# A change to a kernel

A Trainium2 kernel in raw Bass. Each change is traced through the code before it is run; then its result is given, and at the end why.

## The inputs

From the reference program:

~~~python
D_MODEL = 2048
BATCH = 1
SEQ = 256
DEPTH = 1
N_MEM = 256
EPS = 1e-6
CONV_WIDTH = D_MODEL
CONV_K = 31
GLA_HEADS = 4
GLA_DK = D_MODEL // 2
GLA_DV = D_MODEL
GLA_DKH = GLA_DK // GLA_HEADS
GLA_DVH = GLA_DV // GLA_HEADS
GLA_RANK = 16
GLA_TAU = 16.0
CHUNK = 64
MEM_HEADS = 4
MEM_HD = 128
MEM_WIDTH = MEM_HEADS * MEM_HD
N_BRANCH = 3
SPLIT_SIZES = [
    CONV_WIDTH,
    CONV_WIDTH,
    CONV_WIDTH,
    GLA_DK,
    GLA_DK,
    GLA_DV,
    GLA_DV,
    GLA_RANK,
    MEM_WIDTH,
    MEM_WIDTH,
    N_BRANCH * D_MODEL,
]
SPLITS = [int(s) for s in np.cumsum(SPLIT_SIZES)[:-1]]
D_IN = int(sum(SPLIT_SIZES))
_first_inputs = first_inputs
_narrow_inputs = first_inputs
N_HEADS = 16
HEAD_DIM = 128
N_KV_HEADS = 4
KV_REP = N_HEADS // N_KV_HEADS
D_ATTN = N_HEADS * HEAD_DIM
D_KV = N_KV_HEADS * HEAD_DIM
IDX_HEADS = 8
IDX_DIM = 64
TOPK_MAX = 256
Q_BLOCK = 128
SGU_CHUNK = 128
SGU_GROUPS = 16
D_SGU = D_MODEL
SGU_GROUP_DIM = D_SGU // SGU_GROUPS
D_FF = 4 * D_MODEL
def setup_inputs(seed=0):
    out = dict(first_inputs(seed))
    for name, value in second_inputs(seed + 1).items():
        if name != "x":
            out[name + "_2"] = value
    for name, value in third_inputs(seed + 2).items():
        if name != "x":
            out[name + "_3"] = value
    return out
def setup_inputs(seed=0):
    import zlib
    import numpy as np
    out = dict(_drawn_inputs(seed))
    spreads = {}
    factors = {}
    for name, (base, spread) in spreads.items():
        noise = np.random.default_rng([zlib.crc32(name.encode()), seed]).standard_normal(out[name].shape)
        drawn = base * np.exp(spread * noise) if base else spread * noise
        out[name] = __import__('jax').numpy.asarray(drawn.astype(out[name].dtype))
    for name, factor in factors.items():
        out[name] = (out[name] * factor).astype(out[name].dtype)
    return out
~~~

## The kernel

This version passes the check below. Parts that the changes do not touch are left out, as marked.

~~~python
from contextlib import ExitStack
import numpy as np
import concourse.bass as bass
from concourse import mybir
F32 = mybir.dt.float32
F32R = mybir.dt.float32r
ACT = mybir.ActivationFunctionType
ALU = mybir.AluOpType
AX = mybir.AxisListType
P = 128
T = 256
TT = T // P
# ... lines 13 to 16 left out
MEM_HEADS = 4
# ... lines 18 to 63 left out
def build(nc, ins, out, blocks):
    plan = stream_plan(blocks)
    units = [(name, u, kc, cols) for name, n, kc, cols in plan for u in range(n)]
    with ExitStack() as ctx:
# ... lines 68 to 111 left out
        class Tables:
            def __init__(s):
                s.at = tables_at
# ... lines 115 to 117 left out
        class stage:
            def __init__(s):
                s.programs = {}
# ... lines 121 to 198 left out
        def unit_work(eng, quarter, g0, i2, j, epilogue, split, late):
# ... lines 200 to 205 left out
            if not late:
# ... lines 207 to 209 left out
            if late:
                epilogue(i2, j)
            split(i2, j)
        def all_units(eng, quarter, g0, n, epilogue, split, late):
            other = g0 + n >= len(units) or units[g0 + n][2:] != units[g0][2:]
            looped = n - 2 if other else n
            if looped >= 4:
                assert n % 2 == 0
                with eng.Fori(0, looped // 2, 1) as i:
                    for j in range(2):
                        unit_work(eng, quarter, g0, 2 * i, j, epilogue, split, late)
            else:
                looped = 0
            for u in range(looped, n):
                unit_work(eng, quarter, g0, u - u % 2, u % 2, epilogue, split, late)
# ... lines 225 to 261 left out
        class Prod:
            def __init__(s, name, rhs, kind, dst=None, src=None, bias=None, scale=1.0, natural=False, at=0, after=False, rows=P, step=2, split=None, needs_loads=False, sums=None, also=None, before=None, gain=None, feeds=None):
                s.g0 = st.unit
                assert units[s.g0][:2] == (name, 0), (units[s.g0], name)
                s.n = [x[1] for x in plan if x[0] == name][0]
                st.unit += s.n
                s.rhs, s.kind, s.dst, s.src, s.bias, s.scale, s.natural, s.at = rhs, kind, dst, src, bias, scale, natural, at
                s.after, s.rows, s.step = after, rows, step
                s.before = before
                s.also = also
                s.feeds = feeds
                s.written = None
                s.late = units[s.g0][2] < DC
                s.gain = gain
                s.split, s.needs_loads = split, needs_loads
                s.act0, s.mid0 = st.gated, st.mids
                s.split0 = st.splits
                s.fresh = by_quarter(*st.split_by[after if type(after) is str else "last"]) if after else None
                if feeds and len(feeds[2]) == 2:
                    st.gains.append(feeds[2])
                if split or feeds:
                    st.splits += s.n
                    st.split_by[name] = st.split_by["last"] = (st.splits, s.n)
                s.sums, s.sq0, s.added0 = sums, norm_base[0], st.added
                if sums is not None:
                    st.added += s.n + 1
                    norm_base[0] += s.n
                    norm_base[1] += 1
                if kind not in ACT_ONLY + DVE_ONLY:
                    st.gated += s.n
                if kind in ("silu_mul", "gate_add", "mul_add", "relu2"):
                    st.mids += s.n
# ... lines 294 to 336 left out
            def act(s, act):
                all_units(act, round_weights, s.g0, s.n, lambda i2, j: s.act_epilogue(act, i2, j), lambda i2, j: s.act_split(act, i2, j), s.late)
# ... lines 339 to 342 left out
            def part(s, quarter, epilogue, eng, u, part):
                g = s.g0 + u
                if part == 3 and not s.late:
# ... lines 346 to 350 left out
                if part == 3 and s.late:
# ... lines 352 to 416 left out
                    for c in range(2):
                        o = s.dst[:, bass.ds(2 * i2 + (2 * j + c + s.at), 1), :].rearrange("p a t -> p (a t)")
                        a = nc.scalar.activation(o, ps[:, c, :], ACT.Sigmoid if s.kind == "sig" else ACT.Identity,
                                                 bias=vec(s.bias[0], 2 * i2 + (2 * j + c + s.bias[1])) if s.bias else 0.0)
                    a.then_inc(bank_free, 1)
                    return
                if s.also is not None:
                    nc.scalar.activation(s.chunks(s.also, i2, j), s.chunks(s.also, i2, j), ACT.Sigmoid)
                act.wait_ge(bank_free, i2 + (s.g0 + j + 1))
                if s.kind in ("gate_set", "gate_add") and s.bias:
                    for c in range(2):
                        a = nc.scalar.activation(tmp[slot][:, c, :], ps[:, c, :], ACT.Sigmoid,
                                                 bias=vec(s.bias[0], 2 * i2 + (2 * j + c + s.bias[1])))
                else:
                    f = {"sig_mul": ACT.Sigmoid, "silu": ACT.Sigmoid, "silu_mul": ACT.Sigmoid, "gate_set": ACT.Sigmoid, "gate_add": ACT.Sigmoid, "relu2": ACT.Relu}[s.kind]
                    a = nc.scalar.activation(tmp[slot][:, :, :], ps, f)
                a.then_inc(act_ready, 1)
            def dve(s, dve):
                if s.feeds and len(s.feeds[2]) == 2:
                    g, h = (vecs[:, VEC_AT[x]:VEC_AT[x] + DC] for x in s.feeds[2])
                    nc.vector.tensor_tensor(small[:, 0:DC], g, h, ALU.mult).then_inc(gains_in, 1)
                    dve.wait_ge(gains_in, st.gains.index(s.feeds[2]) + 1)
                if s.sums is not None:
                    if s.gain:
                        g = vecs[:, VEC_AT[s.gain]:VEC_AT[s.gain] + DC]
                        nc.vector.tensor_tensor(small[:, 40:40 + DC], g, g, ALU.mult)
                        nc.vector.memset(stat[:, 2:4, :], 0.0)
                    nc.vector.memset(stat[:, 0:2, :], 0.0).then_inc(squares_added, 1)
                if s.kind not in ACT_ONLY:
                    dve.wait_ge(bank_free, s.g0 + 2)
                all_units(dve, rest_of_weights, s.g0, s.n, lambda i2, j: s.dve_epilogue(dve, i2, j), lambda i2, j: s.dve_split(dve, i2, j), s.late)
            def dve_epilogue(s, dve, i2, j):
                if s.kind in ACT_ONLY:
                    return
                slot, ps, d = s.views(i2, j)
                dve.wait_ge(bank_free, i2 + (s.g0 + j + 2))
                if s.kind == "scaled":
                    dve.wait_ge(quarters_done, 4 * i2 + (4 * (s.g0 + j) + 4))
                    nc.vector.scalar_tensor_tensor(out=d, in0=ps, scalar=s.scale, in1=by_token(2), op0=ALU.mult, op1=ALU.mult).then_inc(bank_free, 1)
                    return
                if s.kind == "resid":
                    dve.wait_ge(quarters_done, 4 * i2 + (4 * (s.g0 + j) + 4))
                    nc.vector.tensor_tensor(d, ps, d, ALU.add).then_inc(bank_free, 1)
                    return
                if s.kind == "bias_mul":
                    dve.wait_ge(quarters_done, 4 * i2 + (4 * (s.g0 + j) + 4))
                    for c in range(2):
                        o = s.dst[:, bass.ds(2 * i2 + (2 * j + c), 1), :].rearrange("p a t -> p (a t)")
                        a = nc.vector.scalar_tensor_tensor(out=o, in0=ps[:, c, :], scalar=vec(s.bias, 2 * i2 + (2 * j + c)) if s.bias else 0.0,
                                                           in1=o, op0=ALU.add, op1=ALU.mult)
                    a.then_inc(bank_free, 1)
                    return
                if s.kind == "mul_add":
                    dve.wait_ge(quarters_done, 4 * i2 + (4 * (s.g0 + j) + 4))
                    nc.vector.tensor_tensor(tmp2[slot][:, :, :], ps, s.src[:, bass.ds(2 * i2 + 2 * j, 2), :], ALU.mult).then_inc(dve_mid, 1)
                    dve.wait_ge(dve_mid, i2 + (s.mid0 + j + 1))
                    nc.vector.tensor_tensor(d, tmp2[slot][:, :, :], d, ALU.add).then_inc(bank_free, 1)
                    return
                if s.written:
                    dve.wait_ge(s.written, 2 * (i2 + j) + 2)
                dve.wait_ge(act_ready, i2 + (s.act0 + j + 1))
                t = tmp[slot][:, :, :]
                if s.kind == "sig_mul":
                    last = nc.vector.tensor_tensor(d, t, d, ALU.mult)
                elif s.kind == "silu":
                    last = nc.vector.tensor_tensor(d, ps, t, ALU.mult)
                elif s.kind == "relu2":
                    nc.vector.tensor_tensor(tmp2[slot][:, :, :], t, t, ALU.mult).then_inc(dve_mid, 1)
                    dve.wait_ge(dve_mid, i2 + (s.mid0 + j + 1))
                    last = nc.vector.tensor_tensor(d, tmp2[slot][:, :, :], by_token(2), ALU.mult)
                elif s.kind == "gate_set":
                    last = nc.vector.tensor_tensor(d, t, s.src[:, bass.ds(2 * i2 + 2 * j, 2), :], ALU.mult)
                else:
                    if s.kind == "silu_mul":
                        a = nc.vector.tensor_tensor(tmp2[slot][:, :, :], ps, t, ALU.mult)
                    else:
                        a = nc.vector.tensor_tensor(tmp2[slot][:, :, :], t, s.src[:, bass.ds(2 * i2 + 2 * j, 2), :], ALU.mult)
                    a.then_inc(dve_mid, 1)
                    dve.wait_ge(dve_mid, i2 + (s.mid0 + j + 1))
                    last = nc.vector.tensor_tensor(d, tmp2[slot][:, :, :], d,
# ... lines 497 to 511 stand in the diff
                    p.sp(sp)
                if late:
                    sp.wait_ge(*s.loads_after)
                for src, dst in s.loads:
                    sp.dma_start(dst, ins[src] if type(src) is str else src).then_inc(s.loaded, 16)
                for p in s.prods[late:]:
                    p.sp(sp)
                if s.loads:
                    sp.wait_ge(s.loaded, 16 * len(s.loads))
            def pe(s, pe):
                if s.ahead:
                    s.ahead[0].pe_unit(pe, s.ahead[1])
                for p in s.prods:
                    p.pe(pe)
            def act(s, act):
                if s.pre:
                    s.pre.act(act)
                if s.ahead:
                    s.ahead[0].act_unit(act, s.ahead[1])
                for p in s.prods:
                    p.act(act)
            def dve(s, dve):
                if s.pre:
                    s.pre.dve(dve)
                if s.dve_pre:
                    s.dve_pre(dve)
                if s.ahead:
                    s.ahead[0].dve_unit(dve, s.ahead[1])
                if s.dve_body:
                    s.dve_body(dve, s.prods)
                    return
                for p in s.prods:
                    if p.needs_loads:
                        dve.wait_ge(s.loaded, 16 * len(s.loads))
                    if p.before:
                        dve.wait_ge(bank_free, p.g0 + 2)
                        p.before(dve)
                    p.dve(dve)
        def products(*args, **kw):
            run = Run(*args, **kw)
            with stage() as block:
                @block.sync
                def _(sp):
                    run.sp(sp)
                @block.tensor
                def _(pe):
                    run.pe(pe)
                @block.scalar
                def _(act):
                    run.act(act)
                @block.vector
                def _(dve):
                    run.dve(dve)
            return run
        class Split:
            def __init__(s, groups, make, raw, hi, lo):
                s.groups, s.make, s.raw, s.hi, s.lo = groups, make, raw, hi, lo
                s.made0, s.split0 = st.made, st.splits
                st.made += groups
                st.splits += groups
                st.split_by["last"] = (st.splits, groups)
            def act(s, act):
                for q in range(s.groups):
                    act.wait_ge(split_in, s.made0 + q + 1)
                    nc.scalar.activation(s.hi(q), s.raw(q), ACT.Copy).then_inc(split_hi, 1)
            def dve(s, dve):
                s.make(dve, 0).then_inc(split_in, 1)
                for q in range(s.groups):
                    if q + 1 < s.groups:
                        s.make(dve, q + 1).then_inc(split_in, 1)
                    dve.wait_ge(split_hi, s.split0 + q + 1)
                    nc.vector.tensor_tensor(s.lo(q), s.raw(q), s.hi(q).bitcast(F32), ALU.subtract).then_inc(split_done, 1)
        def G(*a, **k):
            return (a, k)
        nstage = [0]
        def stage_sems(*names):
            nstage[0] += 1
            return [sem(f"s{nstage[0]}_{n}") for n in names]
        def linker(eng, chain):
            count = [0]
            def link(x):
                count[0] += 1
                x.then_inc(chain, 1)
                eng.wait_ge(chain, count[0])
            return link
# ... lines 597 to 742 left out
        def first_product(lead, then, gain, src, split, sums, factors, opening=None, mid=None, loads=(), dve_body=None):
# ... lines 744 to 752 left out
            run = Run(*then, loads=loads, dve_body=dve_body)
# ... lines 754 to 758 left out
            with stage() as block:
                @block.sync
                def _(sp):
# ... lines 762 to 769 left out
                    for src_in, dst_in in loads:
# ... lines 771 to 807 left out
                def _(dve):
# ... lines 809 to 845 left out
                    if dve_body:
                        dve_body(dve, run.prods)
# ... lines 848 to 851 left out
            return (run.loaded if loads else None), (spilled if mid else None)
        class Opening:
            def __init__(s, x, squares, split, gain):
                s.x, s.squares, s.split, s.gain = x, squares, split, gain
                s.x_in = stage_sems(*[f"x_in{q}" for q in range(4)])
                s.vecs_in, s.consts = stage_sems("vecs_in", "consts_in")
                st.splits += 4
                st.split_by["last"] = (st.splits, 4)
                norm_base[0] += 4
# ... lines 861 to 923 left out
        def attention(nh, qk, v, o, pbuf, ptbuf, mask=None, causal=False, side=(), gate=None, split=None, quarters=None, act_first=None, dve_between=None, loads=None, table=None):
            (qk_done, mx_done, exp_done, p_done, chain, tr_done, trc_done, o_done, oc_done) = stage_sems(
                "qk_done", "mx_done", "exp_done", "p_done", "dve_chain", "tr_done", "trc_done", "o_done", "oc_done")
# ... lines 927 to 939 left out
            with stage() as block:
                @block.sync
                def _(sp):
                    for n, p in enumerate(side):
                        if n and loads:
                            loads(sp, qk_done)
                        p.sp(sp)
                @block.tensor
                def _(pe):
# ... lines 949 to 959 left out
                    for h in range(nh):
# ... lines 961 to 973 left out
                        if h:
                            pe.wait_ge(oc_done, h)
# ... lines 976 to 979 left out
                        mm.then_inc(o_done, 1)
                @block.vector
                def _(dve):
# ... lines 983 to 1010 left out
                    def output(h):
                        dve.wait_ge(o_done, h + 1)
                        if gate is None:
                            nc.vector.tensor_copy(o(h), psa[:, 3, 0:T]).then_inc(oc_done, 1)
                        else:
                            nc.vector.tensor_tensor(o(h), psa[:, 3, 0:T], gate[2](h), ALU.mult).then_inc(oc_done, 1)
# ... lines 1017 to 1039 left out
                def _(act):
# ... lines 1041 to 1049 left out
                    def rounded(h):
                        act.wait_ge(oc_done, h + 1)
# ... lines 1052 to 1058 left out
                    for h in range(nh):
# ... lines 1060 to 1066 left out
                        if h >= 2:
                            act.wait_ge(o_done, h - 1)
# ... lines 1069 to 1075 left out
            return side, qk_done, o_done, oc_done
        S = arena
# ... lines 1078 to 1082 left out
            if st.unit == 0:
                opening = Opening(S[0], S[7], (arena_r[4], arena_r[8]), gain)
                first = G(name, pair(4, 8), "scaled", after=True, **lead)
                return first_product(first, then[1:], gain, S[0], split, None, lambda c: vcol(gain, c), opening=opening, **kw)
            src, gain1, feeds, sums = state["left"]
            spill = nc.dram_tensor(f"residual_{gain}", (P, DC, T), F32, kind="Internal").ap()
            state["x"] = spill
            first = G(name, pair(*feeds), "scaled", after=True, **lead)
            return first_product(first, then[1:], gain, src, split, sums, lambda c: small[:, c:c + 1], mid=(spill, S[8], gain1), **kw)
        def block_1(own):
            sb = own.sb
            masks = sb("level_masks", [P, 8, P])
            stt = sb("gla_scores", [P, 2, T])
            alpha_t, wal2 = S[4][0:16, 8, :], S[4][0:16, 12:16, :].rearrange("p c t -> p (c t)")
            U, CV = S[3], S[5]
            (conv_step,) = stage_sems("conv_step")
            K31 = 31
            def taps(dve, group, a, b):
                def ch(buf, cc, lo, hi):
                    return buf[:, bass.ds(4 * group + cc, 1), lo:hi].rearrange("p a t -> p (a t)")
                for n in range(a, b):
                    lag, cc = n // 4, n % 4
                    w = vecs[:, bass.ds(group * (4 * K31) + (VEC_AT["dw_w"] + cc * K31 + K31 - 1 - lag), 1)]
                    if lag == 0:
                        x = nc.vector.tensor_scalar(ch(CV, cc, 0, T), ch(U, cc, 0, T), w, vec("dw_b", 4 * group + cc), ALU.mult, ALU.add)
                    else:
                        dve.wait_ge(conv_step, group * (4 * K31) + (4 * (lag - 1) + cc + 1))
                        x = nc.vector.scalar_tensor_tensor(out=ch(CV, cc, lag, T), in0=ch(U, cc, 0, T - lag), scalar=w,
                                                           in1=ch(CV, cc, lag, T), op0=ALU.mult, op1=ALU.add)
                    x.then_inc(conv_step, 1)
            def first_taps(dve, prods):
                (conv_b,) = prods
                dve.wait_ge(bank_free, conv_b.g0 + 2)
                for u in range(2):
                    conv_b.dve_unit(dve, u)
                dve.wait_ge(bank_free, conv_b.g0 + 2 + 2)
                n = 4 * (conv_b.n - 2)
                for u in range(2, conv_b.n):
                    for part in range(4):
                        conv_b.dve_part(dve, u, part)
                        i = 4 * (u - 2) + part
                        taps(dve, 0, i * 4 * K31 // n, (i + 1) * 4 * K31 // n)
            def other_taps(dve, prods):
                g0, rounds = prods[0].g0, DC // 4 - 1
                dve.wait_ge(bank_free, g0 + 2)
                n = 4 * sum(p.n for p in prods) // rounds
                with dve.Fori(0, rounds, 1) as r:
                    for i in range(n):
                        rest_of_weights(dve, (n // 4) * r, g0 + (i + 2) // 4, (i + 2) % 4)
                        taps(dve, r + 1, i * 4 * K31 // n, (i + 1) * 4 * K31 // n)
            enter("ln_in_g", (G("conv_a", H, "copy", dst=U), G("conv_b", H, "sig_mul", dst=U)), dve_body=first_taps)
            QK, V = S[6], S[7]
            Vn = V[:, :, :].rearrange("p c t -> p (c t)").rearrange("p (t n) -> p t n", t=TT)
            tables = products(G("gla_q", H, "copy", dst=QK, scale=1.0 / 16, step=4), G("gla_k", H, "copy", dst=QK, at=2, step=4),
                              G("gla_v", H, "copy", dst=Vn, natural=True), G("gate0", H, "sig", dst=Y, bias=("b_gate", 0)), dve_body=other_taps,
                              loads=(("level_masks", masks[:, :, :]), ("w_alpha2", wal2)))
            quarter = lambda buf: (lambda q: buf[:, 4 * q:4 * q + 4, :])
            gated = Split(4, lambda dve, q: nc.vector.tensor_tensor(quarter(CV)(q), quarter(CV)(q), quarter(U)(q), ALU.mult),
                          quarter(CV), quarter(arena_r[8]), quarter(arena_r[5]))
            summed = stage_sems("z_done", "z_abs", "z_log", "decays_in")
            layer_norm_silu(CV, "conv_ln_g", "conv_ln_b", S[8], G("conv_z", H, "silu", dst=U), U, gated, lambda q: (conv_step, 4 * K31 * (q + 1)),
                            (G("alpha", H, "copy_small", dst=alpha_t), G("conv_out", pair(8, 5), "bias_mul", after=True, dst=Y, bias="b_conv_out")),
                            lambda alpha: log_decays(alpha, alpha_t, wal2, tables, *summed))
            o_used, top_done = gated_linear_attention(QK, Vn, masks, stt, tables, summed[3])
            O = QK
            M, MH, MQ, MV = S[4], pair(7, 4), S[6], S[5]
            gla_output(O, CV, M, o_used, top_done)
            MVn = MV[:, 0:4, :].rearrange("p c t -> p (c t)").rearrange("p (t n) -> p t n", t=TT)
            products(G("gate2a", H, "sig", dst=Tm, bias=("b_gate", 32)),
                     G("mem_k", MH, "copy", after=True, dst=MQ), G("mem_v", MH, "copy", dst=MVn, natural=True),
                     G("mem_q", H, "copy", dst=MQ, at=4, scale=float(128 ** -0.5)))
            def mem_qk(h, ps):
                for t in range(TT):
                    mm = nc.tensor.matmul(ps[:, t * T:(t + 1) * T], MQ[:, 4 + h, t * P:(t + 1) * P], MQ[:, h, :], start=True, stop=True)
                return mm
            PB = S[8][:, 0:4, :].rearrange("p (b t) s -> p b t s", b=2)
            PT = S[8][:, 4:8, :].rearrange("p (b t) s -> p b t s", b=2)
            _, _, o_done, oc_done = attention(MEM_HEADS, mem_qk, lambda h, s: MVn[:, s, h * P:(h + 1) * P], lambda h: MQ[:, 8 + h, :], PB, PT,
                                        side=(G("gate2b", H, "sig", dst=Tm, at=8, bias=("b_gate", 40)),))
            X = S[5]
# ... lines 1163 to 1169 stand in the diff
            def z_pe(pe):
                pe.wait_ge(tables.loaded, 32)
                pe.wait_ge(bank_free, alpha.g0 + 3)
                for c in range(8):
                    mm = nc.tensor.matmul(psa[:, c // 2, (c % 2) * T:(c % 2 + 1) * T], wal2[:, c * P:(c + 1) * P],
                                          alpha_t, start=True, stop=True)
                mm.then_inc(z_done, 1)
            def z_act(act, n):
                if n == 11:
                    act.wait_ge(z_abs, 9)
                    nc.scalar.activation(LA[:, 0:8, :], LA[:, 0:8, :], ACT.Exp).then_inc(z_log, 1)
                if n == 13:
                    act.wait_ge(z_log, 1)
                    nc.scalar.activation(LA[:, 8:16, :], LA[:, 0:8, :], ACT.Ln, bias=1.0).then_inc(z_log, 1)
            def z_dve(dve, n):
                v = nc.vector
                if 4 <= n < 8:
                    if n == 4:
                        dve.wait_ge(z_done, 1)
                    for c in (2 * n - 8, 2 * n - 7):
                        v.tensor_scalar(B[:, c, :], psa[:, c // 2, (c % 2) * T:(c % 2 + 1) * T], vcol("b_alpha", c), None, ALU.add).then_inc(z_abs, 1)
                if n == 9:
                    dve.wait_ge(z_abs, 8)
                    v.scalar_tensor_tensor(out=LA[:, 0:8, :], in0=B[:, 0:8, :], scalar=-1.0, in1=B[:, 0:8, :], op0=ALU.mult, op1=ALU.min).then_inc(z_abs, 1)
                if n == 11:
                    dve.wait_ge(z_abs, 9)
                    v.tensor_scalar(B[:, 0:8, :], B[:, 0:8, :], 0.0, 1.0 / 16, ALU.min, ALU.mult).then_inc(z_abs, 1)
                if n == 16:
                    dve.wait_ge(z_abs, 10)
                    dve.wait_ge(z_log, 2)
                    v.scalar_tensor_tensor(out=LA[:, 0:8, :], in0=LA[:, 8:16, :], scalar=-1.0 / 16, in1=B[:, 0:8, :], op0=ALU.mult, op1=ALU.add).then_inc(z_abs, 1)
                if 18 <= n < 26:
                    c = n - 18
                    if c == 0:
                        dve.wait_ge(z_abs, 11)
                    v.tensor_tensor_scan(B[:, c, :], LA[:, c, :], LA[:, c, :], 0.0, ALU.add, ALU.bypass).then_inc(decays_in, 1)
            return z_pe, z_act, z_dve
        def gla_output(O, CV, M, o_used, top_done):
            b_sq, b_sums, b_in, b_root, _, _ = norm_base
            gla_z = Prod("gla_z", H, "silu_mul", dst=CV, split=(arena_r[8], arena_r[5]), also=Tm)
            state["gla_z"] = gla_z
            gla_out = Prod("gla_out", pair(8, 5), "mul_add", after=True, dst=Y, src=Tm)
            mem = make_split(M, M, DC, "mem_ln_g", (arena_r[7], arena_r[4]))
            mem_in, folds = stage_sems("mem_in", "squares_folded")
            squares, mem_squares = S[8], S[6]
            n = 4
            mean = psa[:, 0:2, :].rearrange("p b (k t) -> p (b k) t", k=2)
            with stage() as block:
                @block.sync
                def _(sp):
                    gla_z.sp(sp)
                    sp.wait_ge(o_used, 16)
                    sp.dma_start(M[:, :, :], ins["mem_t"]).then_inc(mem_in, 16)
                    gla_out.sp(sp)
                @block.scalar
                def _(act):
                    act.wait_ge(top_done, GLA_HEADS)
                    for h in range(GLA_HEADS):
                        act.wait_ge(o_used, 4 * h + 4)
                        nc.scalar.activation(squares[:, 4 * h:4 * h + 4, :], O[:, 4 * h:4 * h + 4, :], ACT.Square).then_inc(sq_ready, 1)
                        if h < 2:
                            gla_z.act_part(act, 0, h)
                    gla_z.act_part(act, 0, 2)
                    gla_z.act_part(act, 0, 3)
                    root(act, b_in + 1, stat[:, 0:4, :])
                    for u in range(1, gla_z.n):
                        gla_z.act_part(act, u, 0)
                        gla_z.act_part(act, u, 1)
                        gla_z.act_split(act, u - 1 - (u - 1) % 2, (u - 1) % 2)
                        gla_z.act_part(act, u, 2)
                        gla_z.act_part(act, u, 3)
                    gla_z.act_split(act, gla_z.n - 2, 1)
                    for u in range(gla_out.n):
                        for part in range(4):
                            gla_out.act_part(act, u, part)
                            if u == 1:
                                act.wait_ge(mem_in, 16)
                                nc.scalar.activation(mem_squares[:, 4 * part:4 * part + 4, :], M[:, 4 * part:4 * part + 4, :], ACT.Square).then_inc(sq_ready, 1)
                            if u == 3 and part == 0:
                                root(act, b_in + 2)
# ... lines 1250 to 1337 left out
        def gated_linear_attention(QK, Vn, masks, stt, tables, decays_in):
# ... lines 1339 to 1341 left out
            diff_ready, exp_ready, links, top_done, ops_ready, levels_done, scores_ready, o_done, o_used = stage_sems(
                "diff_ready", "exp_ready", "dve_links", "top_done", "ops_ready", "levels_done", "scores_ready", "o_done", "o_used")
# ... lines 1344 to 1348 left out
            with stage() as block:
# ... lines 1350 to 1353 left out
                def _(dve):
# ... lines 1355 to 1382 left out
                    def output(h, c):
                        dve.wait_ge(o_done, 4 * h + c + 1)
# ... lines 1385 to 1460 left out
                def _(pe):
# ... lines 1462 to 1465 left out
                    for h in range(GLA_HEADS):
# ... lines 1467 to 1491 left out
                        for c in range(4):
# ... lines 1493 to 1496 left out
                            nc.tensor.matmul(bank[:, P:T], Vn[:, 1, col:col + P], stt[:, 1, P:T], start=False, stop=True).then_inc(o_done, 1)
# ... lines 1498 to 1506 left out
        def rwkv(own):
# ... lines 1508 to 1515 left out
            tables, spilled = enter("g_pre_3", (G("rwkv_rk", H, "copy", dst=RK), G("rwkv_v", H, "copy", dst=VD),
                     G("rwkv_da", H, "copy", dst=AA, at=12, rows=96)),
                     loads=(("head_ones", blk[:, :]), ("rwkv_w2", S[7][0:96, :, :]), ("chunk_masks", masks64[:, :, :, :]),
# ... lines 1519 to 1649 left out
        def rwkv_scan(own, scan, RK, VD, LW, AA, scan_masks, stored, tables):
            sb = own.sb
            early, late = [[S[7], 0], [S[8], 0]], [[S[6], 0]]
# ... lines 1653 to 1668 left out
            for d in range(2):
# ... lines 1670 to 1681 left out
                q.M1 = carve(late, 512).rearrange("p (c k n) -> p c k n", c=NCH, k=2)
                q.M2 = carve(late, 512).rearrange("p (c k n) -> p c k n", c=NCH, k=2)
                q.SQ1 = two(carve(late, 512))
                q.B = [by(carve(late, 256)) for _ in range(2)]
# ... lines 1686 to 1942 left out
            with stage() as block:
# ... lines 1944 to 1996 left out
                def _(dve):
                    for it in range(NC8):
                        ahead = it + 1 < NC8
                        for n, (name, _, a) in enumerate(STEPS):
# ... lines 2001 to 2010 left out
                            if name == "gram" and ahead:
# ... lines 2012 to 2014 left out
                            if name in ("d8", "b8") and ahead:
                                keys(dve, it + 1, 0 if name == "d8" else 1)
                            if name in ("cz", "tt") and ahead:
# ... lines 2018 to 2207 left out
        def mla(own):
# ... lines 2209 to 2244 left out
            products(G("mla_q_rope", QL, "copy", after=True, dst=RO, scale=scale), G("mla_q_nope", QL, "copy", dst=QN, scale=scale),
                     G("mla_k_nope", KL, "copy", dst=QN, at=8), G("mla_v", KL, "copy", dst=VN, natural=True), dve_body=rotated, sp_first=table_in)
# ... lines 2247 to 2254 left out
            PB = S[4][:, 0:4, :].rearrange("p (b t) s -> p b t s", b=2)
            PT = S[4][:, 4:8, :].rearrange("p (b t) s -> p b t s", b=2)
            (gate_mla,), _, o_done, _ = attention(8, qk, lambda h, s: VN[:, s, h * P:(h + 1) * P], lambda h: OA[:, h, :], PB, PT,
                      side=(G("gate_mla", H, "sig", dst=S[7]),), quarters=28, split=(arena_r[2], arena_r[3]),
                      gate=([S[k][:, 8:12, :] for k in (4, 3)], [S[k][:, 12:16, :] for k in (4, 3)], lambda h: S[4 - h % 2][:, 8 + h // 2, :]))
            ending = products(G("br_mla", pair(2, 3), "mul_add", after=True, dst=S[8], src=S[7], split=(arena_r[5], arena_r[8])),
                              G("w_out_3", pair(5, 8), "copy", after=True, dst=Tm, sums=S[4]), loads=((state["x"], S[6][:, :, :]),),
                              loads_after=(o_done, 8), ahead=(gate_mla, 7))
# ... lines 2263 to 2329 left out
        def sparse_attention(own, tri):
# ... lines 2331 to 2339 left out
            tables, spilled = enter("norm1_g_2", (G("sa_q", H, "copy", dst=Q, scale=float(128 ** -0.5)), G("sa_k", H, "copy", dst=KI),
                     G("sa_v", H, "copy", dst=VN, natural=True), G("sa_qi", H, "copy", dst=KI, at=4),
                     G("sa_ki", H, "copy_small", dst=KI[0:72, 9, :])),
                     loads=(("bucket_onehot", onehot), ("rel_bias", rel[:, :]), ("exchange", exch[:, :]),
# ... lines 2344 to 2461 left out
            PB = S[8][:, 0:4, :].rearrange("p (b t) s -> p b t s", b=2)
            PT = S[8][:, 4:8, :].rearrange("p (b t) s -> p b t s", b=2)
# ... lines 2464 to 2534 left out
            def loads(sp, qk_done):
# ... lines 2536 to 2538 left out
            (_, gate_a), qk_done, o_done, oc_done = attention(
                NH, qk, lambda h, s: VN[:, s, (h // (NH // NKV)) * P:(h // (NH // NKV) + 1) * P], lambda h: Q[:, h, :], PB, PT, mask=MK, causal=True,
                side=(G("sgu_v", H, "copy_groups", natural=True, dst=VS), G("gate_a", H, "sig_mul", dst=Q)), quarters=60,
                act_first=act_first, dve_between=dve_between, loads=loads, table=(dma_b, 48))
            gate_a.written = oc_done
# ... lines 2544 to 2548 left out
            with stage() as block:
# ... lines 2550 to 2557 left out
                def _(pe):
# ... lines 2559 to 2568 left out
                    for q in range(4):
                        gate_a.pe_quarter(pe, 7, q)
                        if q == 1:
                            pe.wait_ge(oc_done, NH)
# ... lines 2573 to 2726 left out
    for d, (after, before) in enumerate(((row < col, row > col), (row > col, row < col))):
# ... lines 2728 to 2750 left out
~~~

## The check

Each version is built for the chip and then run in the instruction-level simulator with its race detector on. The run must end, and the outputs must be finite and agree with the reference within bounds. A version can fail by a data race, a semaphore race, a deadlock, NaN or inf, wrong values, a read of memory that it has not written, or a refusal by the build. The simulator fills memory that was never written with NaN and refuses most reads of bytes that still belong to an earlier tile.

## Change 1, to the kernel above

~~~diff
--- before.py
+++ after.py
@@ -497,15 +497,15 @@
                                                    ALU.mult if s.kind == "silu_mul" else ALU.add)
                 last.then_inc(bank_free, 1)
         class Run:
-            def __init__(s, *args, dve_body=None, loads=(), pre=None, dve_pre=None, loads_after=None, sp_first=None, ahead=None):
+            def __init__(s, *args, dve_body=None, loads=(), pre=None, dve_pre=None, loads_after=None, loads_at=1, sp_first=None, ahead=None):
                 s.sp_first, s.ahead = sp_first, ahead
                 s.prods = [Prod(*a[0], **a[1]) for a in args]
                 s.dve_body, s.loads, s.pre, s.dve_pre = dve_body, loads, pre, dve_pre
-                s.loads_after = loads_after
+                s.loads_after, s.loads_at = loads_after, loads_at
                 if loads:
                     (s.loaded,) = stage_sems("loaded")
             def sp(s, sp):
-                late = 1 if s.loads_after else 0
+                late = s.loads_at if s.loads_after else 0
                 if s.sp_first:
                     s.sp_first(sp)
                 for p in s.prods[:late]:
@@ -1163,7 +1163,7 @@
             ending = products(G("mem_z", H, "silu_mul", dst=MQ, at=8, split=(arena_r[8], arena_r[6])),
                      G("mem_out", pair(8, 6, 8, 12), "mul_add", after=True, dst=Y, src=Tm, split=(arena_r[4], arena_r[2])),
                      G("w_out", pair(4, 2), "resid", after=True, dst=X, needs_loads=True, sums=S[7], gain="final_g", feeds=(arena_r[6], arena_r[3], ("final_g", "norm1_g_2"))), loads=((state["x"], X[:, :, :]),),
-                     loads_after=(o_done, MEM_HEADS), dve_pre=lambda dve: dve.wait_ge(oc_done, MEM_HEADS))
+                     loads_after=(o_done, MEM_HEADS), loads_at=0, dve_pre=lambda dve: dve.wait_ge(oc_done, MEM_HEADS))
             state["left"] = (X, "final_g", (6, 3), ending.prods[-1])
         def log_decays(alpha, alpha_t, wal2, tables, z_done, z_abs, z_log, decays_in):
             B, LA = S[4], S[3]
~~~

### Trace

1. The diff, in order.
 - `Run.__init__` gains `loads_at=1`.
 - It is stored as `s.loads_at`.
 - `Run.sp` uses `late = s.loads_at if s.loads_after else 0` to slice `s.prods`.
 - The `mem_z`/`mem_out`/`w_out` call passes `loads_at=0`. It touches the SP queue order, semaphores `o_done` and `loaded`, and buffer X = `S[5]`. No shape, slot or PSUM bank changes.

2. `Run.sp` by hand. Before, `late`=1: `s.prods[:1]` runs mem_z's `sp`, then `sp.wait_ge(o_done, 4)`, then the DMA of `state["x"]` into X, then mem_out's and w_out's `sp`. After, `late`=0, so `prods[:0]` is empty. The line `if late: sp.wait_ge(*s.loads_after)` tests the same variable. With `late` equal to 0, that condition is false. So the wait is not moved to the front; it is dropped for this call. The DMA into X is then issued with no wait at all, ahead of mem_z's `sp`.

3. Other callers: the mla call keeps `loads_at`=1, so `late`=1 and its wait on `(o_done, 8)` stays. Calls without `loads_after` had 0 and keep 0. Nothing changes there.

4. Who still uses `S[5]`? `MV = S[5]`, and `MVn = MV[:, 0:4, :]` is the destination of `mem_v` and the value operand of the attention: `lambda h, s: MVn[:, s, h * P:(h + 1) * P]`. The last PV matmul, head 3, ends with `mm.then_inc(o_done, 1)`, taking it to 4. The load writes `X[:, :, :]`, all 16 chunks, including chunks 0 to 3. The two accesses therefore overlap in bytes for every head.

5. Does something earlier on SP order it? In the attention stage SP runs `for n, p in enumerate(side): ... p.sp(sp)` with one side product, `gate2b`. Its `loads` is None, so there is no qk_done wait. The body of `Prod.sp` is left out. It streams weights and must be held by buffer reuse at most, which follows progress of gate2b units. The last weight of gate2b has to be issued before the PE can compute that unit, and gate2b units run interleaved with the heads. Such a hold covers earlier units, not the PV matmul of head 3.

6. Could a stage boundary act as a barrier? The class is custom (`s.programs = {}`) and its tail is left out. The removed wait on `o_done` of the previous stage, and `dve_pre=lambda dve: dve.wait_ge(oc_done, MEM_HEADS)`, are both cross-stage waits that a barrier would make needless. The printed lines thus show engines running into the next stage on their own. The Trainium skill (architecture page) says engines have separate instruction streams and meet only through semaphores.

7. Head by head: head 0 reads MVn columns 0:128 for s=0,1 when `o_done` is 0; head 3 reads columns 384:512 before `o_done` is 4. SP, after the end of gate2b's `sp`, sends the X load at once. The DMA may land while heads 2 or 3 are pending, giving a write after read with no order. `mem_v` writes MV even earlier, by an epilogue on ACT.

8. Could a deadlock arise instead? SP has lost a wait and gained none, so mem_z's `sp` follows directly after a DMA that needs nothing. That suspicion closes.

9. The remaining consumers: w_out has `needs_loads=True`, and DVE waits `s.loaded` at 16 × 1 before `tensor_tensor(d, ps, d, ALU.add)`. SP still ends on `sp.wait_ge(s.loaded, 16)`. One DMA raises `loaded` by 16, so no count changes. The source `state["x"]` is a DRAM spill from `enter`, written many stages before. Mem_z splits into arenas 8 and 6, and mem_out into 4 and 2, so neither conflicts with 5.

10. Weighing: the only fault found is the unordered write of `S[5]` against the attention's PV reads. The race detector looks at ordering, not luck of timing, so it would be reported even if the bytes landed late. Wrong values would follow only behind that report. An unseen SP wait inside `Prod.sp` is the residual chance of a pass. The forecast is a data race on `S[5]`.

Verdict before the run: it fails with a data race (chance of passing: 6 in 100).

### Result

The version failed with a data race.

~~~text
RaceCondition: Single-core race (core 0)
WRITE(arena5) without proper synchronization with prior op READ(arena5) which is PE instruction #9341, but this WRITE is only synchronized with PE instructions through #9340. The current op is SDMA packets on HWDGE queue of SP (qSPDynamicHW) engines 0,1,2,3,4,5,6,7,8,9,10,11,12,13,14,15 (#204 on engine 0).
Prior Instruction I-10324 :  PE Matmult wait:S[s8_oc_done]>=3 out=[dt.float32@ps_aux_set+1536:[[2048, 128], [1, 256]]] in=[dt.float32@arena8_set+1536:[[4096, 128], [1, 256]], dt.float32@arena5_set+384:[[4096, 128], [1, 128]]] start_tensor_calc=True stop_tensor_calc=False tile_size=(128, 128) tile_position=(0, 0) 
Current Instruction I-684 :  SP DMACopy out=[dt.float32@arena5_set:[[4096, 128], [1, 4096]]] in=[dt.float32@in_x_t_set:[[4096, 128], [1, 4096]]] queue=qSPDynamicHW mode=Copy oob_is_err=True cce_op=AluOpType.bypass single_packet=False ant_dge_precooked=True  update:S[s9_loaded]+=16
~~~

## Trying a fix

Steps 2, 4 and 7 found it: `late` 0 drops the `o_done` wait, so load I-684 overwrites `arena5` against PE #9341, head 3's read. The repair supplies `(o_done, 4)` on ACT, because blocking SP could withhold `mem_z` weights that attention likely prefetches.

~~~diff
--- before.py
+++ after.py
@@ -505,4 +505,9 @@
                 if loads:
                     (s.loaded,) = stage_sems("loaded")
+            def load(s, eng):
+                if s.loads_after:
+                    eng.wait_ge(*s.loads_after)
+                for src, dst in s.loads:
+                    eng.dma_start(dst, ins[src] if type(src) is str else src).then_inc(s.loaded, 16)
             def sp(s, sp):
                 late = s.loads_at if s.loads_after else 0
@@ -511,8 +516,6 @@
                 for p in s.prods[:late]:
                     p.sp(sp)
-                if late:
-                    sp.wait_ge(*s.loads_after)
-                for src, dst in s.loads:
-                    sp.dma_start(dst, ins[src] if type(src) is str else src).then_inc(s.loaded, 16)
+                if late or not s.loads_after:
+                    s.load(sp)
                 for p in s.prods[late:]:
                     p.sp(sp)
@@ -525,4 +528,6 @@
                     p.pe(pe)
             def act(s, act):
+                if s.loads_after and not s.loads_at:
+                    s.load(act)
                 if s.pre:
                     s.pre.act(act)
~~~

ACT waits for `o_done` 4 before it issues the load, so every read of `MVn` precedes the write. The load still goes out before ACT's `mem_z` work in this `Run`, while SP does not wait for `o_done` here. `loaded` still reaches 16 once, which serves SP and DVE. The new risks are the ACT queue for this DMA and a left-out dependency of the last attention matmul on ACT's next stage. Both look small, since ACT's attention program is issued by then. Chance of passing: 80 in 100.

The patched version passed the check.

The run confirms that a wait on `(o_done, 4)` before the load cures the race; the patched version was not run on a chip. All three hunks ran together. That blocking SP "could withhold" prefetched weights is a guess at left-out lines. The run does not part the wait from the move to ACT. The load comes ahead of ACT's own work on the products but leaves SP's queue, so its place ahead of mem_z's `sp` is no longer set, and ACT's `mem_z` work in this `Run` now waits for attention's last matmul. The guard in `Run.sp` was another place to mend.

## Why change 1 failed

The message gives the rule: a write must be ordered after an earlier read of the same bytes. Before the change, `sp.wait_ge(*s.loads_after)` supplied that order, because `late` was 1 and the last attention matmul raises `o_done` to its final count. A chip could be harmed: the Trainium skill's architecture page calls unsynchronised access to the same memory a real hazard, so head 3 could multiply by residual data. Not run.

The trace in hindsight. Step 2 decided it, and step 4 named the overlapping bytes. Step 7 is false in "while heads 2 or 3 are pending": PE was ordered through #9340 and the first unordered read is head 3's, so head 2's earlier reads were covered. Step 9 is false in "a DRAM spill from `enter`": the message shows the source as `in_x_t_set`. Step 5's weight hold and interleaving, and step 6's lack of a stage barrier, rested on left-out lines; the result settles that no barrier orders the copy after head 3, and fits an order that stops just before it. Step 8's doubt about deadlock closes for the failing version by step 8's own ground, that SP has lost a wait and gained none; the patched version, with its wait on ACT, ran to the end.

To carry over. When a position parameter is allowed to be 0, check every test of its truth: here `late` set the position by its slices, and `if late:` also guarded the wait. Then name the last reads and writes of the load's destination and what orders the load after each.
